# A change to a kernel

A Trainium2 kernel in raw Bass. Each change is traced through the code before it is run; then its result is given, and at the end why.

## The inputs

From the reference program:

~~~python
D_MODEL = 1024
BATCH = 1
SEQ = 256
DEPTH = 1
EPS = 1e-6
D_FF = 2816
MLA_HEADS = 8
MLA_Q_RANK = 384
MLA_KV_RANK = 256
MLA_NOPE = 64
MLA_ROPE = 32
MLA_V = 64
MLA_THETA = 10000.0
MLA_WIDTH = MLA_HEADS * MLA_V
DIL_HEADS = 8
DIL_HEAD_DIM = 64
DIL_PATTERNS = ((128, 1), (512, 4), (2048, 16))
DIL_WIDTH = DIL_HEADS * DIL_HEAD_DIM
ROPE_THETA = 500000.0
ROPE_DIM = DIL_HEAD_DIM // 4
N_BRANCH = 2
Q_BLOCK = 128
NEG = -1e30
IN_SPLITS = (MLA_Q_RANK, MLA_KV_RANK, MLA_ROPE, DIL_WIDTH, DIL_WIDTH, DIL_WIDTH, N_BRANCH * D_MODEL)
IN_DIM = int(sum(IN_SPLITS))
GRID_W = 64
CTX_LEN = 256
CONV_W = 3
M_HEADS = 4
M_HEAD_DIM = 128
M_WIDTH = M_HEADS * M_HEAD_DIM
M_CHUNK = 64
A_HEADS = 4
A_SUB_DIM = 64
A_V_DIM = 2 * A_SUB_DIM
A_WIDTH = A_HEADS * A_V_DIM
ROPE_BASE = 10000.0
ROPE_FREQS = A_SUB_DIM // 4
S_HEADS = 8
S_HEAD_DIM = 64
S_WIDTH = S_HEADS * S_HEAD_DIM
S_GROUPS = 2
S_STATE = 128
S_CHUNK = 64
S_CONV_DIM = S_WIDTH + 2 * S_GROUPS * S_STATE
N_BRANCH_2 = 3
def setup_inputs(seed=0):
    out = dict(first_inputs(seed))
    for name, value in second_inputs(seed + 1).items():
        if name != "x":
            out[name + "_2"] = value
    return out
def setup_inputs(seed=0):
    import zlib
    import numpy as np
    out = dict(_drawn_inputs(seed))
    spreads = {}
    factors = {'ffn2_post_g': 3.69,
     'b_mod_2': 3.35,
     'norm1_g_2': 6.407,
     'norm2_g_2': 5.452,
     'm_conv_w_2': 3.408,
     'm_conv_b_2': 200.0,
     'm_igate_b_2': 200.0,
     'm_fgate_b_2': 2.906,
     'm_norm_g_2': 21.651,
     'a_qnorm_g_2': 8.0,
     'a_knorm_g_2': 8.0,
     'a_lambda_2': 8.0,
     'a_subln_g_2': 22.159,
     's_conv_b_2': 25.104,
     's_d_2': 200.0,
     's_norm_g_2': 8.0}
    for name, (base, spread) in spreads.items():
        noise = np.random.default_rng([zlib.crc32(name.encode()), seed]).standard_normal(out[name].shape)
        drawn = base * np.exp(spread * noise) if base else spread * noise
        out[name] = __import__('jax').numpy.asarray(drawn.astype(out[name].dtype))
    for name, factor in factors.items():
        out[name] = (out[name] * factor).astype(out[name].dtype)
    return out
~~~

## The kernel

This version passes the check below. Parts that the changes do not touch are left out, as marked.

~~~python
from contextlib import ExitStack
import numpy as np
import concourse.bass as bass
from concourse import mybir
F32 = mybir.dt.float32
F32R = mybir.dt.float32r
I32 = mybir.dt.int32
ALU = mybir.AluOpType
ACT = mybir.ActivationFunctionType
AX_X = mybir.AxisListType.X
P = 128
T = 256
TT = 2 * T
D = 1024
DC = D // P
FF = 2816
FC = FF // P
TILE = 1024
RING = 6
EPS = 1e-6
NEG = -1e30
# ... lines 22 to 30 left out
def weight_order():
    order = []
    def ffn(gate, up, down):
        order.extend([(gate, "cols", 0), (up, "cols", 0), (gate, "cols", 1), (up, "cols", 1)])
        for f in range(2, FC):
            order.extend([(down, "down", f - 2), (gate, "cols", f), (up, "cols", f)])
        order.extend([(down, "down", FC - 2), (down, "down", FC - 1)])
# ... lines 38 to 71 left out
AT = {(m, n): t for t, (m, _, n) in enumerate(ORDER)}
# ... lines 73 to 78 left out
VEC, NVEC = columns([
    ("ffn1_pre", 8), ("ffn1_post", 8), ("mix_pre", 8), ("mix_post", 8), ("ffn2_pre", 8), ("ffn2_post", 8),
    ("bgate", 16), ("q_norm", 3), ("kv_norm", 2), ("norm1", 8), ("norm2", 8), ("bmod", 48),
    ("mconv", 24), ("mconv_b", 8), ("mnorm", 4), ("aqn", 1), ("akn", 1), ("subln", 1),
    ("sconv", 24), ("sconv_b", 8), ("sskip", 4), ("snorm", 4), ("fconv", 3 * 2 * FC),
# ... lines 84 to 90 left out
def table_constants():
# ... lines 92 to 129 left out
    count = (abs(i - j) <= 64) * 1.0 + ((i - j) % 4 == 0) * (abs(i - j) <= 256) + ((i - j) % 16 == 0)
    bias = np.where(count > 0, np.log(np.maximum(count, 1.0)), NEG).astype(np.float32)
    put("dil_bias", bias.reshape(2, P, T).transpose(1, 0, 2).reshape(P, 2 * T))
# ... lines 133 to 155 left out
MEM, END_COMMON = regions([
    ("ring", RING * TILE), ("h", DC * T), ("u", DC * TT), ("vec", NVEC), ("cst", NCST),
    ("hidden", 2 * T), ("silu", 2 * T), ("root", T), ("inv", T), ("ones", P), ("small", 448), ("modc", 96),
# ... lines 159 to 172 left out
PARTS, END_PARTS = regions([("ring_hi", RING * TILE), ("ring_lo", RING * TILE), ("u_hi", DC * T), ("u_lo", DC * T),
# ... lines 174 to 177 left out
COND_PLACES = (COND_SUMS + 3 * TILE, END_1, END_1 + TILE)
# ... lines 179 to 181 left out
COND_TURN = (5, 3)
COND_FROM = (5, 5 + DC * 5 + 3)
COND_DONE = tuple(a + DC * b for a, b in zip(COND_FROM, COND_TURN))
# ... lines 185 to 187 left out
for tiles, places in ((tiles_between(("cq", 0), ("dv", 3)), range(6)), (tiles_between(("g1", 0), ("g1", 15)), (4, 5)),
                      (tiles_between(("out1", 0), ("out1", 7)), (4, 5, 0, 1, 2, 3)),
                      (tiles_between(("rows", 0), ("sz", 3)), range(6)),
                      (tiles_between(("wm", 0), ("ws", 3)), range(6, 12)),
                      (tiles_between(("out2", 2), ("out2", 7)), range(6))):
    for i, t in enumerate(tiles):
        SPLIT_TILES.append(t)
# ... lines 195 to 200 stand in the diff
SQUARES = {"q_norm": 3, "kv_norm": 2}
SQ_BASE = {name: sum(SQUARES.get(m, 4) for m in NORMS[:i]) for i, name in enumerate(NORMS)}
SCALED = ["ffn1_pre", "mix_pre", "ffn2_pre", "norm2"]
POSTS = ["ffn1_post", "mix_post", "ffn2_post"]
FFNS = ["1", "2", "3"]
# ... lines 206 to 240 left out
def two_blocks(nc, dram):
    with ExitStack() as ctx:
        start = -(-nc.sbuf_base // 32) * 32
        low = ctx.enter_context(nc.sbuf_tensor("low", [P, SPLIT_AT], F32))
        high = ctx.enter_context(nc.sbuf_tensor("high", [P, END_ALL - SPLIT_AT], F32))
        parts = nc.alloc_sbuf_tensor_at("parts", [P, END_PARTS], F32R, offset=start + 4 * SPLIT_AT)
        psum = ctx.enter_context(nc.psum_tensor("psum", [P, 8, 512], F32))
        sems = {}
        def S(name):
            if name not in sems:
                sems[name] = ctx.enter_context(nc.semaphore(name))
            return sems[name]
# ... lines 253 to 262 left out
        ring = view(MEM, "ring", RING)
        cond_places = [place(at, TILE) for at in COND_PLACES]
# ... lines 265 to 267 left out
        u1 = place(MEM["u"][0], DC * T).rearrange("p (a b) -> p a b", a=DC)
        u2 = view(MEM, "u", DC)
# ... lines 270 to 275 left out
        own_parts = nc.alloc_sbuf_tensor_at("own_parts", [P, RING * TILE], F32R, offset=start + 4 * MEM["ring"][0])
# ... lines 277 to 279 left out
        tile_lo = own_parts[:, :].rearrange("p (a b) -> p a b", a=RING)
# ... lines 281 to 286 left out
        p2_hi = scratch_parts[:, :].rearrange("p (s c t) -> p c s t", s=2, c=DC)
        p2_lo = u_parts[:, :].rearrange("p (c s t) -> p c s t", c=DC, s=2)
        ring_hi, ring_lo, u_hi, u_lo, hidden_hi, hidden_lo = (
            parts[:, a:a + width].rearrange("p (a b) -> p a b", a=n)
            for (a, width), n in zip(PARTS.values(), (RING, RING, DC, DC, 2, 2)))
# ... lines 292 to 295 left out
        modc = view(MEM, "modc", 48)
# ... lines 297 to 379 left out
        block = ctx.enter_context(nc.Block())
        @block.sync
        def _(sp_):
            sp_.dma_start(h, dram["x"]).then_inc(S("x_loaded"), 16)
            for s in range(RING):
                sp_.dma_start(ring[:, s, :], dram["stream"][s]).then_inc(S(f"slot{s}_loaded"), 16)
            with sp_.Fori(1, NT // RING) as i:
                for s in range(RING):
                    sp_.wait_ge(S("tiles_used"), (i - 1) * RING + s + 1)
                    sp_.dma_start(ring[:, s, :], dram["stream"][bass.ds(i * RING + s, 1)].rearrange("a p n -> (a p) n"))\
                       .then_inc(S(f"slot{s}_loaded"), 16)
            for t in range(NT // RING * RING, NT):
                sp_.wait_ge(S("tiles_used"), t - RING + 1)
                sp_.dma_start(ring[:, t % RING, :], dram["stream"][t]).then_inc(S(f"slot{t % RING}_loaded"), 16)
            for n in range(DC):
                sp_.wait_ge(S("result_ready"), n + 1)
                sp_.dma_start(dram["out"][n], h[:, n, :]).then_inc(S("stored"), 16)
            sp_.wait_ge(S("stored"), 16 * DC)
        @block.tensor
        def _(pe):
            def tile_wait(t, more=0):
                pe.wait_ge(S(f"slot{t % RING}_loaded"), more * 16 + 16 * (t // RING + 1))
                return ring[:, t % RING, :]
            def cols(t, out, rhs, more=0, chunk_ready=lambda k: None):
                w = tile_wait(t, more)
# ... lines 405 to 408 left out
            def split_weights(t):
                pe.wait_ge(S("weights_split"), SPLIT_INDEX[t] + 1)
                return upper_places[:, SPLIT_PLACE[t], :], tile_lo[:, t % RING, :]
            def split_cols(t, out, hi, lo, chunk_ready=lambda k: None):
                w = split_weights(t)
                for k in range(DC):
                    chunk_ready(k)
# ... lines 416 to 422 stand in the diff
                pe.matmul(out, w_hi[:, cols_], x_hi, start=start, stop=False, **kw)
                pe.matmul(out, w_hi[:, cols_], x_lo, start=False, stop=False, **kw)
                return pe.matmul(out, w_lo[:, cols_], x_hi, start=False, stop=stop, **kw)
            def split_wide(name, toks, hi, lo, banks):
                for kk in range(4):
# ... lines 428 to 447 left out
            def ffn(k):
                base = FC * k
                def gate_up(par, t, more=0, hid=None):
                    if hid is not None:
                        pe.wait_ge(S("hidden_ready"), hid)
                    for a in range(2):
                        w = split_tile(k, t + a, more)
                        for c_ in range(DC):
                            if t < 2:
                                pe.wait_ge(S("input_split"), DC * k + c_ + 1)
                            mm = split_product(half_bank(PJ[par], a), w, slice(c_ * P, (c_ + 1) * P),
                                               (u_hi[:, c_, :], u_lo[:, c_, :]),
                                               c_ == 0, c_ == DC - 1)
                        mm.then_inc(S("tiles_used"), 1)
                def down(par, t, hid, first, last, more=0):
                    w = split_tile(k, t, more)
# ... lines 464 to 479 left out
                with pe.Fori(1, FC // 2 - 1) as i:
# ... lines 481 to 484 left out
                down(0, 3 * FC - 2, base + FC - 1, False, False)
                down(1, 3 * FC - 1, base + FC, False, True)
            def modulation(k, who):
                pe.wait_ge(S("cond_steps"), COND_DONE[k])
# ... lines 489 to 509 left out
            u1k = lambda k: u1[:, k, :]
# ... lines 511 to 516 left out
            for n in range(3):
                split_project(f"cq{n}", chunk_ready=lambda k: pe.wait_ge(S("input_parts"), INPUT_PARTS["mix_pre"] + k + 1))
# ... lines 519 to 522 left out
            for k in range(DC):
                mm = pe.matmul(bank("kr")[64:96, 0:T], wkr[:, k, :], u1[:, k, :], start=k == 0, stop=k == DC - 1)
# ... lines 525 to 639 left out
            for n in range(8):
                split_cols(AT[("out1", n)], acc[n], lambda k: p1_hi[:, k, :], lambda k: p1_lo[:, k, :],
                           lambda k: pe.wait_ge(S("input_parts"), INPUT_PARTS["merged1"] + k + 1))
# ... lines 643 to 656 left out
            split_project("rows", bank("rows"), *both_parts,
                          chunk_ready=lambda k: pe.wait_ge(S("input_parts"), INPUT_PARTS["norm1"] + k + 1))
# ... lines 659 to 801 left out
            wide("av", 4, lambda k, n: u2[:, k, n * P:(n + 1) * P], (0, 1, 2, 3))
# ... lines 803 to 897 left out
            for n in range(8):
# ... lines 899 to 901 left out
                else:
                    split_cols(AT[("out2", n)], acc[n], lambda k: p1_hi[:, k, :], lambda k: p1_lo[:, k, :],
                               lambda k: pe.wait_ge(S("input_parts"), INPUT_PARTS["merged2"] + k + 1))
# ... lines 905 to 907 left out
        def _(act):
# ... lines 909 to 916 left out
                    act.activation(to[:, 2 * k:2 * k + 2, :], chunk2(k), ACT.Square, scale=scale).then_inc(S("squares"), 1)
            def take_root(name, features):
                i = NORM_AT[name]
                act.wait_ge(S("sums"), i + 1)
                if i:
# ... lines 922 to 930 stand in the diff
                for j in range(first, last):
                    upper(k, j)
            def upper(k, j, more=0):
                t = AT[(f"gate{FFNS[k]}", 0)] + j
                act.wait_ge(S(f"slot{t % RING}_loaded"), more * 16 + 16 * (t // RING + 1))
                if k or j >= RING or not isinstance(more, int):
                    act.wait_ge(S("tiles_used"), more * RING + (t - RING + 1))
                act.activation(ring_hi[:, j % RING, :], ring[:, t % RING, :], ACT.Copy)\
                   .then_inc(S("upper_ready"), 1)
            def upper_hidden(par, count):
                act.wait_ge(S("hidden_ready"), count + 1)
                act.activation(hidden_hi[:, par, :], hidden[:, par, :], ACT.Copy)\
                   .then_inc(S("hidden_upper"), 1)
            def feed_forward(k, gate):
                for par in range(2):
                    gate(par, par, k > 0)
                    upper(k, 6 + 3 * par)
                    upper_hidden(par, FC * k + par)
                    upper(k, 7 + 3 * par)
                    upper(k, 8 + 3 * par)
                with act.Fori(0, FC // 2 - 2) as i:
                    for par in range(2):
                        gate(par, i * 2 + (2 + par), True, i)
                        upper(k, 12 + 3 * par, i)
                        upper_hidden(par, i * 2 + (FC * k + 2 + par))
                        upper(k, 13 + 3 * par, i)
                        upper(k, 14 + 3 * par, i)
                for par in range(2):
                    gate(par, FC - 2 + par, True)
                    upper_hidden(par, FC * k + FC - 2 + par)
            def ffn(k):
                base = FC * k
                def gate(par, f, reuse, more=None):
                    used = AT[(f"up{FFNS[k]}", f)] + 1 if more is None else \
                        more * RING + (AT[(f"up{FFNS[k]}", 2 + par)] + 1)
# ... lines 966 to 969 left out
                feed_forward(k, gate)
            def ffn_conv():
                base = 2 * FC
                def gate(par, f, reuse, more=None):
                    used = AT[("up3", f)] + 1 if more is None else more * RING + (AT[("up3", 2 + par)] + 1)
                    act.wait_ge(S("tiles_used"), used)
                    act.wait_ge(S("hidden_ready"), f + (base - 1))
                    for s, dst in enumerate((cg, ca)):
                        act.activation(dst[:, par, :], half_bank(PJ[par], s), ACT.Identity,
                                       scale=vec[:, bass.ds(f + (VEC["fconv"] + FC * (2 + s)), 1)])\
# ... lines 980 to 982 left out
                feed_forward(2, gate)
            def weight_upper(t):
                i = SPLIT_INDEX[t]
                act.wait_ge(S(f"slot{t % RING}_loaded"), 16 * (t // RING + 1))
                last = [u for u in SPLIT_TILES[:i] if SPLIT_PLACE[u] == SPLIT_PLACE[t]]
                act.wait_ge(S("tiles_used"), max([t - RING] + last[-1:]) + 1)
                act.activation(upper_places[:, SPLIT_PLACE[t], :], ring[:, t % RING, :], ACT.Copy)\
                   .then_inc(S("weight_uppers"), 1)
            def merged_upper(merged, name, tiles={}):
                for n in range(DC):
                    act.wait_ge(S("merged"), (8 if name == "merged2" else 0) + n + 1)
                    act.activation(p1_hi[:, n, :], merged[:, n, :], ACT.Copy).then_inc(S("input_uppers"), 1)
                    for t in tiles.get(n, ()):
                        weight_upper(t)
            def copy_bank(name, dst, src=None, func=ACT.Copy, **kw):
                product_ready(act, name)
                act.activation(dst, bank(name)[:, 0:T] if src is None else src, func, **kw).then_inc(read_done(name), 1)
            act.dma_start(vec, dram["vec"]).then_inc(S("vectors_loaded"), 16)
# ... lines 1001 to 1006 left out
            input_uppers(0, "scaled", 0)
            uppers(0, 1, RING)
            act.dma_start(cst, dram["cst"]).then_inc(S("tables_loaded"), 16)
            act.dma_start(lam_p, dram["lam"].partition_broadcast(P)).then_inc(S("tables_loaded"), 16)
            act.dma_start(pos_i, dram["pos"].partition_broadcast(P)).then_inc(S("tables_loaded"), 16)
            act.dma_start(wuq, dram["wuq"]).then_inc(S("small_weights"), 16)
            act.dma_start(wkr, dram["wkr"]).then_inc(S("small_weights"), 16)
# ... lines 1014 to 1019 left out
            post_squares("ffn1_post", AT[("down1", FC - 1)])
# ... lines 1021 to 1023 left out
            for n in range(DC):
                act.wait_ge(S("scaled"), DC + n + 1)
                act.activation(p1_hi[:, n, :], u1[:, n, :], ACT.Copy).then_inc(S("input_uppers"), 1)
# ... lines 1027 to 1050 left out
            for n in range(2):
                act.activation(vd[:, n, :], psum[:, n, :], ACT.Copy).then_inc(S("vd_copied"), 1)
# ... lines 1053 to 1055 left out
            for n in range(2):
                act.activation(va[:, n, :], psum[:, 2 + n, :], ACT.Copy).then_inc(S("va_copied"), 1)
# ... lines 1058 to 1061 left out
            def exps(k):
# ... lines 1063 to 1066 left out
                for j in range(2):
                    src = sbias[:, k % 2, j, :] if k < 8 else psum[:, k % 2, j * T:(j + 1) * T]
                    act.activation(prob[:, k % 2, j, :], src, ACT.Exp, bias=negmax[:, x + j:x + j + 1],
                                   scale=1.0 if k < 8 else SCALE_MLA, accum_out=den[:, x + j:x + j + 1])\
                       .then_inc(S("exps"), 1)
            def turned(k):
# ... lines 1073 to 1075 left out
                act.activation(probt[:, k % 2, :, :], psum[:, 2 + k % 2, :], ACT.Copy).then_inc(S("turned_copied"), 1)
# ... lines 1077 to 1079 left out
            for k in range(16):
                copy_bank(f"g1_{k}", gates[:, k, :], None, ACT.Tanh, scale=0.5, bias=bhalf[:, k:k + 1])
# ... lines 1082 to 1093 left out
            input_uppers(1, "scaled", 16)
            uppers(1, 2, RING)
            act.preload_act_table(ACT.Silu)
            ffn(1)
            post_squares("ffn2_post", AT[("down2", FC - 1)])
            act.wait_ge(S("ctx_loaded"), 16)
            squares("ctx", lambda k: ctx_raw[:, 2 * k:2 * k + 2, :], lambda k: act.wait_ge(S("sums"), 8))
            take_root("ctx", D)
# ... lines 1102 to 1111 stand in the diff
            weight_upper(AT[("rows", 0)])
            take_root("norm1", D)
            shift_half(1)
            for i in range(1, 5):
                weight_upper(AT[("rows", 0)] + i)
            def conv(i, between=None):
# ... lines 1118 to 1124 left out
                act.activation(dst, src, ACT.Identity, scale=v(table, 8 + wt)).then_inc(S("conv_center2"), 1)
                evacuated(act, name)
                act.activation(dst, dst, ACT.Silu, bias=v(table + "_b", wt)).then_inc(S("conv_done"), 1)
# ... lines 1128 to 1133 left out
            act.activation(sp, sp, ACT.Ln, bias=1.0).then_inc(S("rows_log"), 1)
# ... lines 1135 to 1137 left out
            for n in range(4):
                act.activation(mv[:, n, :], psum[:, n, :], ACT.Copy).then_inc(S("mv_copied"), 1)
# ... lines 1140 to 1146 left out
            act.activation(t0, psum[:, 0, :], ACT.Copy).then_inc(S("cols_copied"), 1)
            act.wait_ge(S("cols_turned"), 2)
            for n in range(2):
                act.activation(tc[:, 2 * n:2 * n + 2], psum[:, 1 + n, :], ACT.Copy).then_inc(S("cols_copied"), 1)
            for n in range(4):
                copy_bank(f"sz{n}", sz[:, n, :], None, ACT.Silu)
            def m_scores(hd):
# ... lines 1154 to 1156 left out
                act.activation(mst[:, 0:4, :], psum[:, 2:4, :], ACT.Copy, scale=SCALE_M).then_inc(S("m_scores_part"), 1)
                act.activation(mst[:, 4:6, :], psum[:, 2, :], ACT.Copy, scale=SCALE_M).then_inc(S("m_scores_copied"), 1)
# ... lines 1159 to 1176 left out
            for g in range(2):
                act.wait_ge(S("sg_ready"), g + 1)
                act.activation(sg[:, g, 0:4, :], psum[:, 2:4, :], ACT.Copy).then_inc(S("sg_part"), 1)
                act.activation(sg[:, g, 4:6, :], psum[:, 2, :], ACT.Copy).then_inc(S("sg_copied"), 1)
# ... lines 1181 to 1198 left out
            act.activation(tmp[:, 4:8, :], psum[:, 2:4, :], ACT.Sqrt, scale=1.0 / 128, bias=eps).then_inc(S("branch_roots"), 1)
            copy_bank("aq2", aq[:, 2, :])
            act.wait_ge(S("branch_sums"), 2)
            act.activation(hidden, psum[:, 6, :], ACT.Sqrt, scale=1.0 / 256, bias=eps).then_inc(S("branch_roots"), 1)
            copy_bank("aq3", aq[:, 3, :])
            for n in range(4):
                copy_bank(f"ak{n}", ak[:, n, :], bank(f"ak{n}"))
                if n == 1:
                    act.wait_ge(S("branches"), 1)
                    act.activation(bp[:, 0, 0], ym, ACT.Copy).then_inc(S("branch_uppers"), 1)
                if n == 2:
                    act.wait_ge(S("branches"), 5)
                    act.activation(bp[:, 2, 0], ys, ACT.Copy).then_inc(S("branch_uppers"), 1)
# ... lines 1212 to 1216 left out
            for n in range(4):
                act.activation(av[:, n, :], psum[:, n, :], ACT.Copy).then_inc(S("av_copied"), 1)
            act.wait_ge(S("branches"), 5)
            copy_bank("krow", krow_r, bank("krow")[0:8, :], ACT.Sqrt, scale=1.0 / 64, bias=eps[0:8, :])
            copy_bank("rq", rq, bank("rq")[:, 0:16], ACT.Sqrt, scale=1.0 / 64, bias=eps)
            copy_bank("g2_16", gates[:, 16, :], None, ACT.Tanh, scale=0.5)
            def a_exps(i):
# ... lines 1224 to 1227 left out
                for b in range(2):
                    act.activation(prob2[:, i % 2, b, :], psum[:, (0 if i % 2 == 0 else 6) + b, :], ACT.Exp,
                                   bias=negmax[:, x + b:x + b + 1], scale=rq[:, 2 * i + b:2 * i + b + 1],
                                   accum_out=den[:, x + b:x + b + 1]).then_inc(S("a_exps"), 1)
            a_exps(0)
            for i in range(8):
# ... lines 1234 to 1240 left out
                act.activation(probt2[:, i % 2], psum[:, 2, :], ACT.Copy).then_inc(S("a_turned_copied"), 1)
# ... lines 1242 to 1244 left out
            def head_root(hd):
                act.wait_ge(S("branch_sums"), 3 + hd)
                act.activation(tmp[:, 4 + hd, :], half_bank((0, 1, 6, 7)[hd], 0), ACT.Sqrt, scale=1.0 / 128, bias=eps)\
                   .then_inc(S("branch_roots"), 1)
            def head_upper(hd):
                act.wait_ge(S("branches"), 6 + hd)
                act.activation(bp[:, 1, 0, hd], ya[:, hd, :], ACT.Copy).then_inc(S("branch_uppers"), 1)
# ... lines 1252 to 1266 left out
            merged_upper(merged2, "merged2", {1: [AT[("wm", 2)]], 2: [AT[("wat", 2)], AT[("ws", 2)]],
                                              3: [AT[("wm", 3)]], 4: [AT[("wat", 3)], AT[("ws", 3)]]})
            for n in range(2, 8):
                weight_upper(AT[("out2", n)])
# ... lines 1271 to 1280 stand in the diff
        @block.vector
        def _(dve):
            steps = [0]
            def link(ins):
# ... lines 1285 to 1287 left out
            inverse_used = {"ffn1_post": ("scaled", 8), "mix_pre": ("post_scaled", 8), "q_norm": ("scaled", 16),
                            "kv_norm": ("q_scaled", 3), "mix_post": ("kv_scaled", 2), "ffn2_pre": ("post_scaled", 16),
                            "ffn2_post": ("scaled", 24), "ctx": ("post_scaled", 24), "norm1": ("prescaled", 8)}
# ... lines 1291 to 1303 left out
            def post(name, g):
                p = POSTS.index(name)
                invert(name)
                for n in range(DC + 1):
# ... lines 1308 to 1310 left out
                    if n:
                        dve.wait_ge(S("post_scaled"), 8 * p + n)
                        dve.scalar_tensor_tensor(out=h[:, n - 1, :], in0=tmp[:, n - 1, :], scalar=0.5,
                                                 in1=h[:, n - 1, :], op0=ALU.mult, op1=ALU.add)\
                           .then_inc(S("residual"), 1)
            def lower(k, j, more=0):
                t = AT[(f"gate{FFNS[k]}", 0)] + j
                dve.wait_ge(S("upper_ready"), more * RING + (3 * FC * k + j + 1))
                dve.tensor_tensor(ring_lo[:, j % RING, :], ring[:, t % RING, :], ring_hi[:, j % RING, :],
                                  ALU.subtract).then_inc(S("lower_ready"), 1)
            def lower_hidden(par, count):
                dve.wait_ge(S("hidden_upper"), count + 1)
                dve.tensor_tensor(hidden_lo[:, par, :], hidden[:, par, :], hidden_hi[:, par, :],
# ... lines 1324 to 1329 stand in the diff
                for j in early:
                    lower(k, j)
                scale_into(norm, [u1[:, n, :] for n in range(DC)], [h[:, n, :] for n in range(DC)], g, sem,
                           lambda n: lower_input(k, n - 2) if n >= 2 else None)
                lower_input(k, DC - 2)
                lower_input(k, DC - 1)
                for j in late:
                    lower(k, j)
            def feed_forward(k, product):
                def condition(i, par):
                    for g in ((0,), (1, 2))[par]:
                        dve.wait_ge(S(f"cond_tile{g}"), i * 16 + (16 * DC * k + 16))
                        dve.wait_ge(S("cond_steps"), i * COND_TURN[k] + COND_FROM[k])
                        for who in ((1, 0) if k == 0 and g < 2 else (0,)):
                            acc_ = (cond_sums_ctx if who else cond_sums)[g]
                            dve.scalar_tensor_tensor(out=acc_, in0=cond_places[g], scalar=small[:, bass.ds(i * 2 + who, 1)],
                                                     in1=acc_, op0=ALU.mult, op1=ALU.add).then_inc(S("cond_steps"), 1)
                for par in range(2):
                    product(par, par)
# ... lines 1349 to 1362 stand in the diff
                        turn(i, condition)
                    turn(DC, lambda i, par: None)
                else:
                    with dve.Fori(0, FC // 2 - 2) as i:
                        turn(i, lambda i, par: None)
                for par in range(2):
                    product(par, FC - 2 + par)
                    lower_hidden(par, FC * k + FC - 2 + par)
            def ffn(k):
                def multiply(par, f):
                    dve.wait_ge(S("silus"), f + (FC * k + 1))
                    dve.tensor_tensor(hidden[:, par, :], silu[:, par, :], half_bank(PJ[par], 1), ALU.mult)\
                       .then_inc(S("hidden_ready"), 1)
                feed_forward(k, multiply)
            def ffn_conv():
                base = 2 * FC
                def side(dst, s, par, f, tap):
                    a, b = (slice(1, T), slice(0, T - 1)) if tap == 0 else (slice(0, T - 1), slice(1, T))
                    w = vec[:, bass.ds(f + (VEC["fconv"] + FC * (2 * tap + s)), 1)]
                    dve.scalar_tensor_tensor(out=dst[:, par, a], in0=half_bank(PJ[par], s)[:, b], scalar=w,
                                             in1=dst[:, par, a], op0=ALU.mult, op1=ALU.add).then_inc(S("conv_sides"), 1)
# ... lines 1384 to 1395 left out
                feed_forward(2, chunk)
            def mod_copy(n0, n1, who, count):
                dve.wait_ge(S("cond_products"), count)
                dve.tensor_tensor(modc[:, n0:n1, who],
                                  psum[:, MOD, 2 * n0:2 * n1].rearrange("p (n b) -> p n b", b=2)[:, :, who],
                                  vec[:, VEC["bmod"] + n0:VEC["bmod"] + n1], ALU.add).then_inc(S("mod_ready"), 1)
            def clear_sums(k):
                for a in cond_sums + (cond_sums_ctx if k == 0 else []):
                    dve.memset(a, 0.0).then_inc(S("cond_steps"), 1)
# ... lines 1405 to 1409 left out
            begin_feed_forward(0, "ffn1_pre", range(1), range(1, RING), lambda n: v("ffn1_pre", n), "scaled")
# ... lines 1411 to 1414 left out
            post("ffn1_post", "ffn1_post")
            mod_copy(0, 24, 0, 1)
            def input_lower(i, dst, whole, upper_):
                dve.wait_ge(S("input_uppers"), i + 1)
                dve.tensor_tensor(dst, whole, upper_, ALU.subtract).then_inc(S("input_parts"), 1)
# ... lines 1420 to 1426 stand in the diff
            input_lower_1(DC - 1)
            link(dve.tensor_scalar(row_bias, v("row_bias"), c("sign", 1), None, ALU.mult))
            link(dve.tensor_scalar(bhalf, vec[:, VEC["bgate"]:VEC["bgate"] + 16], 0.5, None, ALU.mult))
            link(dve.tensor_scalar(g_half, vec[:, VEC["mnorm"]:VEC["mnorm"] + 4], 0.5, None, ALU.mult))
            link(dve.tensor_scalar(g_sub, v("subln"), 1.0 - LAM_INIT, None, ALU.mult))
            lp = lam_p.rearrange("p (a b n) -> p a b n", a=2, b=2)
            link(dve.tensor_tensor(lp[:, :, 0, :], lp[:, :, 0, :], lp[:, :, 1, :], ALU.mult))
            dve.tensor_reduce(lam[:, 0:2], lp[:, :, 0, :], AX_X, ALU.add).then_inc(S("lam_sums"), 1)
# ... lines 1435 to 1439 left out
            link(dve.tensor_scalar(turns[:, :, 1, :], turns[:, :, 1, :], 0.25, None, ALU.add))
            link(dve.tensor_scalar(turns, turns, MAGIC, None, ALU.add))
            link(dve.tensor_scalar(turns, turns, -MAGIC, None, ALU.add))
            for part in two_pi_parts():
                link(dve.scalar_tensor_tensor(out=ang, in0=turns, scalar=-part, in1=ang, op0=ALU.mult, op1=ALU.add))
            link(dve.tensor_scalar(ang[:, :, 1, :], ang[:, :, 1, :], float(np.pi / 2), None, ALU.add))
# ... lines 1446 to 1450 left out
            def rotate(x, rows, name, sin, cos, t, heads, done):
# ... lines 1452 to 1459 left out
                dve.tensor_tensor(x, x, tt, ALU.add).then_inc(S(done), 1)
# ... lines 1461 to 1475 left out
            def maxima(k):
# ... lines 1477 to 1481 left out
                if k < 8:
                    link(dve.scalar_tensor_tensor(out=sbias[:, k % 2], in0=src, scalar=SCALE_64,
                                                  in1=c("dil_bias", TT).rearrange("p (j n) -> p j n", j=2),
                                                  op0=ALU.mult, op1=ALU.add))
# ... lines 1486 to 1504 left out
            link(dve.tensor_tensor(lam[:, 4:5], lam[:, 3:4], lam[:, 2:3], ALU.subtract))
            link(dve.tensor_scalar(lam[:, 5:6], lam[:, 4:5], -LAM_INIT, None, ALU.add))
# ... lines 1507 to 1513 left out
            for n in range(8):
                name = f"m1_{n}"
                product_ready(dve, name)
                link(dve.scalar_tensor_tensor(out=rt[:, 0:T], in0=gates[:, n, :], scalar=1.0, in1=bank(name)[:, 0:T],
                                              op0=ALU.add, op1=ALU.mult))
                dve.scalar_tensor_tensor(out=rt[:, T:TT], in0=gates[:, 8 + n, :], scalar=1.0, in1=bank(name)[:, T:TT],
                                         op0=ALU.add, op1=ALU.mult).then_inc(read_done(name), 1)
                evacuated(dve, name)
                dve.tensor_tensor(merged1[:, n, :], rt[:, 0:T], rt[:, T:TT], ALU.add).then_inc(S("merged"), 1)
                dve.wait_ge(S("merged"), n + 1)
                if n:
                    input_lower(INPUT_PARTS["merged1"] + n - 1, p1_lo[:, n - 1, :], merged1[:, n - 1, :], p1_hi[:, n - 1, :])
            input_lower(INPUT_PARTS["merged1"] + 7, p1_lo[:, 7, :], merged1[:, 7, :], p1_hi[:, 7, :])
            dve.wait_ge(S("input_parts"), INPUT_PARTS["merged1"] + DC)
# ... lines 1528 to 1530 left out
            begin_feed_forward(1, "ffn2_pre", range(2), range(2, RING), lambda n: v("ffn2_pre", n), "scaled")
            ffn(1)
            post("ffn2_post", "ffn2_post")
            def modulated_gain(n, m, who, g):
                link(dve.scalar_tensor_tensor(out=gmod[:, 8 * n:8 * n + 8], in0=modc[:, m:m + 8, who], scalar=1.0,
                                              in1=vec[:, VEC[g]:VEC[g] + 8], op0=ALU.add, op1=ALU.mult))
            modulated_gain(0, 8, 1, "norm1")
            modulated_gain(1, 8, 0, "norm1")
            scale_into("ctx", [u2[:, n, 0:T] for n in range(DC)], [ctx_raw[:, n, :] for n in range(DC)],
# ... lines 1540 to 1545 left out
            link(dve.tensor_scalar(mhalf, modc[:, 16:24, 0], 0.5, None, ALU.mult))
            scale_into("norm1", [u2[:, n, T:TT] for n in range(DC)], [h[:, n, :] for n in range(DC)],
# ... lines 1548 to 1561 left out
            dve.tensor_scalar(z, raw, c("sign", 1), row_bias, ALU.mult, ALU.add).then_inc(S("rows_z"), 1)
            def conv(i):
# ... lines 1564 to 1574 left out
                link(dve.scalar_tensor_tensor(out=dst[hi], in0=src[lo], scalar=v(table, wt), in1=dst[hi], op0=ALU.mult,
                                              op1=ALU.add))
                dve.scalar_tensor_tensor(out=dst[lo], in0=src[hi], scalar=v(table, 16 + wt), in1=dst[lo], op0=ALU.mult,
                                         op1=ALU.add).then_inc(read_done(name), 1)
# ... lines 1579 to 1581 left out
            link(dve.scalar_tensor_tensor(out=sp, in0=z, scalar=0.0, in1=sp, op0=ALU.max, op1=ALU.add))
# ... lines 1583 to 1585 left out
            link(dve.tensor_tensor_scan(bsum[fw, :], one(TT, 0), da[fw, :], 0.0, ALU.mult, ALU.add))
            link(dve.tensor_tensor_scan(bsum[bw, ::-1], one(TT, 32), da[bw, ::-1], 0.0, ALU.mult, ALU.add))
            product_ready(dve, "ish")
            dve.scalar_tensor_tensor(out=r0[0:64, :], in0=bank("ish")[0:64, :], scalar=v("row_ibias", 0, 0, 64),
                                     in1=bsum[0:64, :], op0=ALU.add, op1=ALU.subtract).then_inc(read_done("ish"), 1)
# ... lines 1591 to 1622 left out
            def m_args(i):
# ... lines 1624 to 1630 left out
                dve.tensor_tensor(arg[:, i % 2], psum[:, i % 2, 0:T].unsqueeze(1).broadcast_to([P, 4, T]),
                                  t0[:, :, row:row + 1].broadcast_to([P, 4, T]), ALU.add).then_inc(S("m_args"), 1)
# ... lines 1633 to 1637 left out
            def m_out(i):
# ... lines 1639 to 1644 left out
                if d:
                    dve.wait_ge(S("m_out"), i + 1)
                    link(dve.tensor_tensor(ym[:, hd, :], ym[:, hd, :], inv, ALU.add))
# ... lines 1648 to 1662 left out
            def s_args(hd):
                dve.wait_ge(S("s_rows"), hd + 1)
                dve.wait_ge(S("cols_copied"), 3)
                for d in range(2):
# ... lines 1667 to 1670 left out
                    dve.tensor_tensor(arg[:, d].rearrange("p s (j t) -> p s j t", j=4),
                                      row.unsqueeze(1).broadcast_to([P, 4, 4, CHUNK]),
                                      col.broadcast_to([P, 4, 4, CHUNK]), ALU.add).then_inc(S("s_args"), 1)
# ... lines 1674 to 1693 left out
            for f in range(4):
                link(dve.scalar_tensor_tensor(out=ys[:, f, :], in0=sx[:, f, T:TT], scalar=v("sskip", f), in1=ys[:, f, :],
                                              op0=ALU.mult, op1=ALU.add))
# ... lines 1697 to 1702 left out
            dve.scalar_tensor_tensor(out=ym, in0=mo, scalar=1.0, in1=ym, op0=ALU.add, op1=ALU.mult)\
# ... lines 1704 to 1709 left out
            for n, b, whole in ((1, 0, ym), (2, 2, ys)):
                dve.wait_ge(S("branch_uppers"), n)
                dve.tensor_tensor(bp[:, b, 1], whole, bp[:, b, 0], ALU.subtract).then_inc(S("branch_parts"), 1)
# ... lines 1713 to 1741 left out
            def a_combine(i):
# ... lines 1743 to 1747 left out
                dve.scalar_tensor_tensor(out=prob2[:, i % 2, 0, :], in0=prob2[:, i % 2, 1, :], scalar=rden[:, x + 1:x + 2],
                                         in1=prob2[:, i % 2, 0, :], op0=ALU.mult, op1=ALU.add).then_inc(S("a_probs"), 1)
# ... lines 1750 to 1764 left out
            def head_lower(hd):
                dve.wait_ge(S("branch_uppers"), 3 + hd)
                dve.tensor_tensor(bp[:, 1, 1, hd], ya[:, hd, :], bp[:, 1, 0, hd], ALU.subtract)\
# ... lines 1768 to 1774 left out
            for n in range(8):
                for s in range(3):
# ... lines 1777 to 1780 left out
                    ins = dve.scalar_tensor_tensor(out=dst, in0=gates[:, 8 * s + n, :], scalar=1.0,
                                                   in1=bank(name)[:, s % 2 * T:(s % 2 + 1) * T], op0=ALU.add, op1=ALU.mult)
# ... lines 1783 to 1787 left out
                link(dve.tensor_tensor(hidden[:, 0, :], hidden[:, 0, :], hidden[:, 1, :], ALU.add))
                dve.tensor_tensor(merged2[:, n, :], hidden[:, 0, :], silu[:, 0, :], ALU.add).then_inc(S("merged"), 1)
                dve.wait_ge(S("merged"), 8 + n + 1)
                if n:
                    input_lower(INPUT_PARTS["merged2"] + n - 1, p1_lo[:, n - 1, :], merged2[:, n - 1, :], p1_hi[:, n - 1, :])
            input_lower(INPUT_PARTS["merged2"] + 7, p1_lo[:, 7, :], merged2[:, 7, :], p1_hi[:, 7, :])
            for j in range(4):
                lower(2, j)
            dve.wait_ge(S("tiles_used"), AT[("out2", 7)] + 1)
            for n in range(DC):
                dve.scalar_tensor_tensor(out=h[:, n, :], in0=acc[n], scalar=mhalf[:, n:n + 1], in1=h[:, n, :],
                                         op0=ALU.mult, op1=ALU.add).then_inc(S("added"), 1)
            dve.wait_ge(S("added"), 8)
            begin_feed_forward(2, "norm2", (), range(4, RING), lambda n: gmod[:, 16 + n:17 + n], "prescaled")
            ffn_conv()
            dve.wait_ge(S("tiles_used"), AT[("down3", FC - 1)] + 1)
            for n in range(DC):
                dve.scalar_tensor_tensor(out=h[:, n, :], in0=acc[n], scalar=modc[:, 40 + n, 0:1], in1=h[:, n, :],
                                         op0=ALU.mult, op1=ALU.add).then_inc(S("result_ready"), 1)
        @block.gpsimd
        def _(pool):
            def weights_lower(first, last):
                for i in range(SPLIT_INDEX[first], SPLIT_INDEX[last] + 1):
                    t = SPLIT_TILES[i]
                    pool.wait_ge(S("weight_uppers"), i + 1)
# ... lines 1813 to 1835 stand in the diff
                sgn = 1 - 2 * d
                pool.affine_select(out=a, in_=a, compare_op=ALU.is_ge, fill=NEG, base=0,
                                   pattern=[[-sgn * P, 2], [sgn, T]], channel_multiplier=-sgn)\
                    .then_inc(S(f"{name}_masked"), 1)
            weights_lower(AT[("rows", 0)], AT[("sz", 3)])
            for i in range(8):
                causal("m", i, i % 2, i % 2)
            for hd in range(8):
                for d in range(2):
# ... lines 1845 to 1850 stand in the diff
        e = 2.0 ** (int(np.floor(np.log2(rest))) - 7)
        parts.append(float(np.floor(rest / e) * e))
        rest -= parts[-1]
    return parts + [float(np.float32(rest))]
def _chunks(a):
# ... lines 1856 to 1893 left out
def _vectors(x):
# ... lines 1895 to 1897 left out
    for name, src in [("ffn1_pre", "ffn1_pre_g"), ("ffn1_post", "ffn1_post_g"), ("mix_pre", "mix_pre_g"),
                      ("mix_post", "mix_post_g"), ("ffn2_pre", "ffn2_pre_g"), ("ffn2_post", "ffn2_post_g"),
                      ("bgate", "b_gate"), ("q_norm", "q_norm_g"), ("kv_norm", "kv_norm_g"), ("norm1", "norm1_g_2"),
# ... lines 1901 to 1907 left out
    fc = x["ffn_conv_w_2"][0].reshape(3, 2, FC, P)[:, ::-1]
# ... lines 1909 to 1917 left out
def kernel(**inputs):
# ... lines 1919 to 1924 left out
    arrays = {
        "conditioning": np.ascontiguousarray(
            np.asarray(x["w_mod_2"])[0].reshape(DC, P, 2, 3, TILE).transpose(2, 0, 3, 1, 4)).reshape(6 * DC, P, TILE),
        "stream": _stream(x), "vec": _vectors(x), "cst": table_constants(),
        "x": tokens(x["x"]), "ctx": tokens(x["ctx_2"]),
# ... lines 1930 to 1935 left out
    dram = {n: nc.dram_tensor(n, a.shape, I32 if n == "pos" else F32, kind="ExternalInput").ap()
            for n, a in arrays.items()}
    dram["out"] = nc.dram_tensor("out", (DC, P, T), F32, kind="ExternalOutput").ap()
    two_blocks(nc, dram)
# ... lines 1940 to 1942 left out
~~~

## The check

Each version is built for the chip and then run in the instruction-level simulator with its race detector on. The run must end, and the outputs must be finite and agree with the reference within bounds. A version can fail by a data race, a semaphore race, a deadlock, NaN or inf, wrong values, a read of memory that it has not written, or a refusal by the build. The simulator fills memory that was never written with NaN and refuses most reads of bytes that still belong to an earlier tile. The race detector takes semaphore waits and drains, with what follows from them, as order. Queue order serves between TensorE's matmuls and transposes, except in the row-tile case below; on another engine it does not order a compute instruction's write after an earlier compute instruction's read, whatever the distance. It also counts as data races, when nothing orders them, two engines on one PSUM bank and 32-partition quadrant, reads included; two matmuls from different row tiles of one tiling mode into one bank and quadrant; and two Pool instructions in which different Q7 cores both read or both write the same 16 partitions, the cores being counted from each operand's start partition. A wait on an engine's compute instruction covers its earlier compute instructions. Most reads of SBUF or PSUM bytes last written under another tensor's name are refused, padding included.

## Change 1, to the kernel above

~~~diff
--- before.py
+++ after.py
@@ -195,6 +195,9 @@
         SPLIT_PLACE[t] = places[i % len(places)]
 SPLIT_INDEX = {t: i for i, t in enumerate(SPLIT_TILES)}
 INPUT_PARTS = {"mix_pre": 0, "merged1": DC, "ctx": 2 * DC, "norm1": 3 * DC, "merged2": 4 * DC}
+LOWERS_2 = FC - 2
+def gpsimd_lowers(j):
+    return j >= 8 and j % 3 == 2
 NORMS = ["ffn1_pre", "ffn1_post", "mix_pre", "q_norm", "kv_norm", "mix_post", "ffn2_pre", "ffn2_post",
          "ctx", "norm1", "norm2"]
 NORM_AT = {name: i for i, name in enumerate(NORMS)}
@@ -416,7 +419,12 @@
                     mm = split_product(out, w, slice(k * P, (k + 1) * P), (hi(k), lo(k)), k == 0, k == DC - 1)
                 mm.then_inc(S("tiles_used"), 1)
             def split_tile(k, j, more=0):
-                pe.wait_ge(S("lower_ready"), more * RING + (3 * FC * k + j + 1))
+                if not isinstance(more, int):
+                    j, more = j + RING, more - 1
+                if gpsimd_lowers(j):
+                    pe.wait_ge(S("lower_ready_2"), more * 2 + (LOWERS_2 * k + (j - 8) // 3 + 1))
+                else:
+                    pe.wait_ge(S("lower_ready"), more * 4 + ((3 * FC - LOWERS_2) * k + j + 1 - max(0, (j - 8) // 3 + 1)))
                 return ring_hi[:, j % RING, :], ring_lo[:, j % RING, :]
             def split_product(out, w, cols_, x, start, stop, **kw):
                 (w_hi, w_lo), (x_hi, x_lo) = w, x
@@ -922,9 +930,8 @@
                     act.wait_ge(S("inverses"), i)
                 act.activation(root, half_bank(SUMS, 0), ACT.Sqrt, scale=1.0 / features, bias=eps)\
                    .then_inc(S("roots"), 1)
-            def input_uppers(k, name, count, before=lambda n: None):
+            def input_uppers(k, name, count):
                 for n in range(DC):
-                    before(n)
                     act.wait_ge(S(name), count + n + 1)
                     act.activation(u_hi[:, n, :], u1[:, n, :], ACT.Copy).then_inc(S("input_upper"), 1)
             def uppers(k, first, last):
@@ -1102,10 +1109,8 @@
             def shift_half(s):
                 for n in range(DC):
                     act.wait_ge(S("prescaled"), 8 * s + n + 1)
-                    x = u2[:, n, s * T:(s + 1) * T]
-                    act.activation(x, x, ACT.Identity, bias=modc[:, n, 1 - s:2 - s]).then_inc(S("modulated"), 1)
-                    act.wait_ge(S("modulated"), DC * s + n + 1)
-                    act.activation(p2_hi[:, n, s], x, ACT.Copy).then_inc(S("input_uppers"), 1)
+                    act.activation(p2_hi[:, n, s], u2[:, n, s * T:(s + 1) * T], ACT.Identity,
+                                   bias=modc[:, n, 1 - s:2 - s]).then_inc(S("input_uppers"), 1)
             squares("norm1", lambda k: h[:, 2 * k:2 * k + 2, :], lambda k: act.wait_ge(S("residual"), 16 + 2 * k + 2),
                     to=sq_late)
             shift_half(0)
@@ -1271,10 +1276,10 @@
             uppers(2, 0, 4)
             squares("norm2", lambda k: h[:, 2 * k:2 * k + 2, :], lambda k: act.wait_ge(S("added"), 2 * k + 2))
             take_root("norm2", D)
-            def shift(n):
+            for n in range(DC):
                 act.wait_ge(S("prescaled"), 16 + n + 1)
-                act.activation(u1[:, n, :], u1[:, n, :], ACT.Identity, bias=modc[:, 24 + n, 0:1]).then_inc(S("modulated"), 1)
-            input_uppers(2, "modulated", 16, shift)
+                act.activation(u_hi[:, n, :], u1[:, n, :], ACT.Identity, bias=modc[:, 24 + n, 0:1])\
+                   .then_inc(S("input_upper"), 1)
             uppers(2, 4, RING)
             act.preload_act_table(ACT.Silu)
             ffn_conv()
@@ -1324,6 +1329,11 @@
                                   ALU.subtract).then_inc(S("hidden_split"), 1)
             def lower_input(k, n):
                 dve.wait_ge(S("input_upper"), DC * k + n + 1)
+                if k == 2:
+                    dve.scalar_tensor_tensor(out=u_lo[:, n, :], in0=u1[:, n, :], scalar=modc[:, 24 + n, 0:1],
+                                             in1=u_hi[:, n, :], op0=ALU.add, op1=ALU.subtract)\
+                       .then_inc(S("input_split"), 1)
+                    return
                 dve.tensor_tensor(u_lo[:, n, :], u1[:, n, :], u_hi[:, n, :], ALU.subtract)\
                    .then_inc(S("input_split"), 1)
             def begin_feed_forward(k, norm, early, late, g, sem):
@@ -1349,14 +1359,12 @@
                     lower(k, 6 + 3 * par)
                     lower_hidden(par, FC * k + par)
                     lower(k, 7 + 3 * par)
-                    lower(k, 8 + 3 * par)
                 def turn(i, beside):
                     for par in range(2):
                         product(par, i * 2 + (2 + par))
                         lower(k, 12 + 3 * par, i)
                         lower_hidden(par, i * 2 + (FC * k + 2 + par))
                         lower(k, 13 + 3 * par, i)
-                        lower(k, 14 + 3 * par, i)
                         beside(i, par)
                 if k < 2:
                     with dve.Fori(0, DC) as i:
@@ -1420,7 +1428,10 @@
             def input_lower_1(n):
                 input_lower(INPUT_PARTS["mix_pre"] + n, p1_lo[:, n, :], u1[:, n, :], p1_hi[:, n, :])
             def input_lower_2(s, n):
-                input_lower(INPUT_PARTS[("ctx", "norm1")[s]] + n, p2_lo[:, n, s], u2[:, n, s * T:(s + 1) * T], p2_hi[:, n, s])
+                dve.wait_ge(S("input_uppers"), INPUT_PARTS[("ctx", "norm1")[s]] + n + 1)
+                dve.scalar_tensor_tensor(out=p2_lo[:, n, s], in0=u2[:, n, s * T:(s + 1) * T],
+                                         scalar=modc[:, n, 1 - s:2 - s], in1=p2_hi[:, n, s], op0=ALU.add,
+                                         op1=ALU.subtract).then_inc(S("input_parts"), 1)
             scale_into("mix_pre", [u1[:, n, :] for n in range(DC)], [h[:, n, :] for n in range(DC)],
                        lambda n: v("mix_pre", n), "scaled", lambda n: input_lower_1(n - 2) if n >= 2 else None)
             input_lower_1(DC - 2)
@@ -1813,23 +1824,42 @@
                     pool.tensor_tensor(tile_lo[:, t % RING, :], ring[:, t % RING, :], upper_places[:, SPLIT_PLACE[t], :],
                                        ALU.subtract).then_inc(S("weights_split"), 1)
                 pool.wait_ge(S("weights_split"), SPLIT_INDEX[last] + 1)
-            def condition_tiles(k):
+            def lower(k, j, more=0):
+                t = AT[(f"gate{FFNS[k]}", 0)] + j
+                pool.wait_ge(S("upper_ready"), more * RING + (3 * FC * k + j + 1))
+                pool.tensor_tensor(ring_lo[:, j % RING, :], ring[:, t % RING, :], ring_hi[:, j % RING, :],
+                                   ALU.subtract).then_inc(S("lower_ready_2"), 1)
+            def feed_forward(k):
                 after = (2, 4, 5) if k == 0 else (1, 2, 3)
-                for g in range(3):
-                    pool.dma_start(cond_places[g], dram["conditioning"][3 * DC * k + g]).then_inc(S(f"cond_tile{g}"), 16)
-                with pool.Fori(1, DC) as i:
+                if k < 2:
                     for g in range(3):
-                        pool.wait_ge(S("cond_steps"), i * COND_TURN[k] + (COND_FROM[k] - COND_TURN[k] + after[g]))
-                        pool.dma_start(cond_places[g], dram["conditioning"][bass.ds(i * 3 + (3 * DC * k + g), 1)]
-                                       .rearrange("a p n -> (a p) n")).then_inc(S(f"cond_tile{g}"), 16)
+                        pool.dma_start(cond_places[g], dram["conditioning"][3 * DC * k + g]).then_inc(S(f"cond_tile{g}"), 16)
+                for par in range(2):
+                    lower(k, 8 + 3 * par)
+                if k < 2:
+                    with pool.Fori(0, DC - 1) as i:
+                        for par in range(2):
+                            lower(k, 14 + 3 * par, i)
+                            for g in ((0,), (1, 2))[par]:
+                                pool.wait_ge(S("cond_steps"), i * COND_TURN[k] + (COND_FROM[k] + after[g]))
+                                pool.dma_start(cond_places[g], dram["conditioning"][bass.ds(i * 3 + (3 * DC * k + 3 + g), 1)]
+                                               .rearrange("a p n -> (a p) n")).then_inc(S(f"cond_tile{g}"), 16)
+                    for i in (DC - 1, DC):
+                        for par in range(2):
+                            lower(k, 14 + 3 * par, i)
+                else:
+                    with pool.Fori(0, FC // 2 - 2) as i:
+                        for par in range(2):
+                            lower(k, 14 + 3 * par, i)
+                pool.wait_ge(S("lower_ready_2"), LOWERS_2 * (k + 1))
             pool.wait_ge(S("cond_ready"), 1)
-            condition_tiles(0)
+            feed_forward(0)
             weights_lower(AT[("cq", 0)], AT[("out1", 7)])
             pool.wait_ge(S("residual"), 16)
             pool.dma_start(ctx_raw, dram["ctx"]).then_inc(S("ctx_loaded"), 16)
             pool.memset(colr[64:P], 0.0).then_inc(S("colr_zero"), 1)
             pool.wait_ge(S("colr_zero"), 1)
-            condition_tiles(1)
+            feed_forward(1)
             def causal(name, n, x, d):
                 pool.wait_ge(S(f"{name}_args"), n + 1)
                 a = arg[:, x, 2:4, :] if d == 0 else arg[:, x, 0:2, :]
@@ -1845,6 +1875,7 @@
                     causal("s", 2 * hd + d, d, d)
             pool.wait_ge(S("s_masked"), 16)
             weights_lower(AT[("wm", 0)], AT[("out2", 7)])
+            feed_forward(2)
 def two_pi_parts():
     parts, rest = [], TWO_PI
     for _ in range(3):
~~~

### Trace

1. Hunks in order.
- `LOWERS_2 = 20` and `gpsimd_lowers(j)` give tiles 8, 11, ..., 65 of each feed-forward to Pool.
- PE `split_tile` waits on `lower_ready_2` or a recounted `lower_ready`.
- ACT `input_uppers` loses `before`.
- ACT `shift_half` no longer writes shifted `u2`; it writes `p2_hi` directly with the bias, and `modulated` goes.
- ACT norm2 shift writes `u_hi` directly; `u1` stays unshifted.
- DVE `lower_input(2, n)` and `input_lower_2` add the shift inside the subtraction.
- DVE drops lowers 8, 11 and 14/17 per turn.
- Pool gets `lower`, and `feed_forward(k)` in place of `condition_tiles(k)`, plus a call for k = 2.

2. Do the counts match? One feed-forward has 66 tiles. Pool does 8 and 11, then 14+6i and 17+6i for nine turns: 20, last 17+48 = 65. For k < 2 the nine turns are `Fori(0, 7)` plus i = 7, 8; for k = 2, `Fori(0, 9)`. DVE does 0..5, then 6, 7, 9, 10, then four per turn for nine turns: 6+4+36 = 46 = 66 − 20. Both agree with the constants.

3. PE waits. j = 7 wants 46k+8, and `(7-8)//3+1 = 0` gives that. j = 8 wants 20k+1. j = 10 wants 46k+10, since ten of tiles 0..10 are DVE's. j = 64 gives 65−19 = 46; j = 65 gives 20. In the loop (i = 1..9) a base tile 5 becomes j = 11 with `more` = i−1: first trip 20k+2, i = 5 gives 20k+10, which is tile 35, and i = 9 gives tile 59 at 20k+18. The loop's call lines are left out, but `Fori(1, FC // 2 - 1)` followed by tiles 64 and 65 leaves tiles 10..63, 54 = 9·6. No early wait here.

4. Pool's buffers: `ring_lo[:, j % RING]` is slot 2 or 5. Could Pool overwrite slot 2 at j = 8 while PE still reads j = 2? Pool waits `upper_ready` at 3·FC·k+9; ACT issued that upper after `tiles_used` covered tile 2. PE's use of tile 2 follows DVE's lower 2. For refill, sync waits `tiles_used`, and PE's use of tile 8 follows its wait on `lower_ready_2`. Reads of `ring` and `ring_hi` by Pool are therefore ordered before their next writes. All three operands are SBUF, legal for Pool.

5. Deadlock? In turn i Pool lowers 14+6i, then waits `cond_steps` for i·TURN+FROM+after[0]. The old loop at i+1 had the same number. That step needs DVE's product f = 2i+2, hence gate tile 5+6i, which Pool lowered in the previous turn (tile 5 itself is DVE's). For par 1 the gate is tile 8+6i, again lowered earlier. ACT's upper 14+6i needs use of tile 8+6i, also lowered earlier. DVE's condition in turn i reads a tile whose DMA Pool issued in turn i−1. No cycle.

6. norm2. ACT waits `prescaled` 16+n+1 and forms `u_hi = round(u1 + b)`; DVE waits `input_upper` 16+n+1 and forms `(u1 + b) − u_hi`. PE takes `u_hi[:, c_, :]` and `u_lo[:, c_, :]`, so unshifted `u1` is harmless in this feed-forward. The removed `modulated` wait served only the in-place copy there.

7. norm1 and ctx. `p2_hi[:, n, s]` is the rounded `u2 + b`; DVE waits `INPUT_PARTS + n + 1` and forms the matching remainder. The scalar is a [P, 1] column of `modc`, legal. Split products from these parts get the shifted input.

8. The removed write, though, was `act.activation(x, x, ACT.Identity, bias=modc[...])` with `x = u2[:, n, s*T:(s+1)*T]`. Does anything besides the splits read `u2`? Yes, and the line is unchanged: `wide("av", 4, lambda k, n: u2[:, k, n * P:(n + 1) * P], (0, 1, 2, 3))`. It hands all eight chunks and all four 128-token blocks of raw `u2` to TensorE. `split_wide` takes `hi` and `lo`; this call takes neither.

9. Is `u2` restored before that? The printed Pool program has no write of `u2`. ACT's printed lines now contain none. DVE's printed writers are the two `scale_into` calls for ctx and norm1, which produce only the gain times the normalised input. Where `u_parts` lies is in left-out lines. Had `p2_lo` covered `u2`, the passing version's av read would meet bytes last written under another name, a refusal, unless something rewrote them; no printed line does. So the printed code has av depending on the in-place shift.

10. Effect: before, av multiplied `x·g·inv + shift`; now `x·g·inv`. The missing shift is `modc[:, 0:8, who]`, which includes `b_mod_2` scaled by 3.35. It flows through `av[:, n, :]`, the attention output `ya`, the merge and the residual `h` to the output. All these bytes are written and finite, so neither NaN nor an unwritten read follows. Ordering is not broken: `u2`'s DVE writes precede ACT's `prescaled` wait, then `input_uppers`, `input_parts` and PE's `chunk_ready` waits. Projections aq and ak are in left-out lines and are not needed for the verdict.

11. Remaining place: does hidden code wait on `modulated`? No printed line still does; left-out lines cannot settle it, and no deadlock is claimed.

12. Weighing: the divided lowering, its counts and the conditioning stream hold, and the norm2 fold is exact. The fold for `u2` loses the shift for its remaining raw reader, av, on every schedule. The forecast is finite but wrong values; the residual doubt is a left-out line that rebuilds `u2`.

Verdict before the run: it gives wrong values (chance of passing: 12 in 100).

### Result

The version passed the check.

## Why change 1 passed

A near version failed with a data race:

~~~text
RaceCondition: Single-core race (core 0)
READ(parts_49) without proper synchronization with prior op WRITE(parts_49) which is Pool instruction #10, but this READ is only synchronized with Pool instructions through #9.
Prior Instruction I-8972 :  PL TensorTensor wait:S[upper_ready]>=12 out=[dt.float32r@parts_49_set+11264:[[17408, 128], [1, 1024]]] in=[dt.float32@low_set+5120:[[21200, 128], [1, 1024]], dt.float32r@parts_49_set+5120:[[17408, 128], [1, 1024]]] op=AluOpType.subtract  update:S[lower_ready_2]++1
[cut]
~~~

From that version to this one:

~~~diff
--- before.py
+++ after.py
@@ -420,4 +420,6 @@
                 mm.then_inc(S("tiles_used"), 1)
             def split_tile(k, j, more=0):
+                if not isinstance(more, int):
+                    j, more = j + RING, more - 1
                 if gpsimd_lowers(j):
                     pe.wait_ge(S("lower_ready_2"), more * 2 + (LOWERS_2 * k + (j - 8) // 3 + 1))
~~~

The riskiest place is how PE chooses its wait inside the loop. There `more` is a loop variable, and in the first trip the base index `j` is one ring turn behind the tile being used. Loop tile 11 has base 5, and `gpsimd_lowers(5)` is false although Pool lowers tile 11.

The near version then took the DVE branch: `more * 4 + 46k + j + 1` gives `lower_ready` >= 10 for k = 0 and trip 1, with no wait on Pool's `lower_ready_2`. The message fits. `upper_ready>=12` is Pool's `lower(0, 11)`, and its `ring_hi` input offset 5120 is slot 5. The unsynchronized read is PE's matmul on `ring_lo`: only PE's waits in `split_tile` differ between the two versions.

In this version `j, more = j + RING, more - 1` makes that call j = 11, more = 0. The wait becomes `lower_ready_2` >= 2, the count after tiles 8 and 11. Trip 5 gives 10 for tile 35, and trip 9 gives 18 for tile 59. The shift also corrects base 4's `lower_ready` count: tile 10 is the tenth DVE lower, and the near version's wait on `lower_ready` asked for only nine.

The deciding rule is the check's: semaphore waits, not timing, order engines.

Dropping the in-place shift of `u2` did av no harm, since the result passed. Likely `u2` is rebuilt before av reads it.

On a chip. No chip run of this version is shown, and a pass in the simulator leaves that open.

The trace in hindsight. Step 8 is right that av reads `u2`. Steps 9 and 10 went wrong, and step 12 repeats their error when it says the fold loses the shift for av on every schedule. "So the printed code has av depending on the in-place shift" does not follow from seeing no printed rewrite.

The printed view `u_parts[:, :].rearrange("p (c s t) -> p c s t", c=DC, s=2)` has `u2`'s own order and its size, DC·2·T = DC·TT. `p2_hi` uses another order, `(s c t)`. That suggests `p2_lo` is written over `u2`. By the check's rule on bytes written under another name, av's plain read then needs a rewrite of `u2` even in the passing kernel, likely from the high and low parts, which carry the shift. Step 9 stated this very condition, then took the opposite branch.

Step 5 has a slip: gate tile 5+6i is not lowered in the previous turn. For i = 1 it is tile 11, before the loop; for later i it is Pool's tile 17+6(i−2), two turns back. The conclusion of no cycle stands.

Step 3's counts are right, and the index shift that they trace closed the near version's race.

To carry over. When a loop's waits are divided between two engines by tile index, evaluate the selector on the tile really used in the first trip, not the loop's base index. When an in-place update is removed, check whether a view of the same size and order already overwrites those bytes before calling a later reader stale.
